# A change to a kernel

A Trainium2 kernel in raw Bass. Each change is traced through the code before it is run; then its result is given, and at the end why.

## The inputs

From the reference program:

~~~python
D_MODEL = 1024
BATCH = 1
SEQ = 2048
DEPTH = 1
CHUNK = 64
MEM_LEN = 256
D_CONV = 3 * D_MODEL // 8
CONV_K = 31
D_POOL = 3 * D_MODEL // 8
POOL_WINDOWS = (2, 4, 8, 16)
N_POOL_GROUPS = len(POOL_WINDOWS)
POOL_GROUP = D_POOL // N_POOL_GROUPS
D_MEM = D_MODEL - D_CONV - D_POOL
N_MEM_HEADS = 4
MEM_HEAD_DIM = D_MEM // N_MEM_HEADS
D_MIX = D_CONV + D_POOL + D_MEM
D_IN = 2 * D_CONV + D_POOL + D_MEM
D_FF = 11 * D_MODEL // 4
FFN_K = 3
LN_EPS = 1e-5
DEEPNORM_ALPHA = (2.0 * DEPTH) ** 0.25
DEEPNORM_BETA = (8.0 * DEPTH) ** -0.25
kernel_name = "hybrid_conv_pool_memxattn_deepnorm_encoder"
_drawn_inputs = setup_inputs
def setup_inputs(seed: int = 0) -> dict:
    key = jax.random.key(seed)
    ks = jax.random.split(key, 24)
    f32 = jnp.float32
    nrm = lambda k, shape, s: jax.random.normal(k, shape, f32) * s
    L = DEPTH
    return {
        "x": nrm(ks[0], (BATCH, SEQ, D_MODEL), 1.0),
        "mem": nrm(ks[1], (BATCH, MEM_LEN, D_MODEL), 1.0),
        "ln0_g": 1.0 + nrm(ks[2], (D_MODEL,), 0.02),
        "ln0_b": nrm(ks[3], (D_MODEL,), 0.02),
        "w_in": nrm(ks[4], (L, D_MODEL, D_IN), D_MODEL ** -0.5),
        "conv_w": nrm(ks[5], (L, CONV_K, D_CONV), CONV_K ** -0.5),
        "conv_b": nrm(ks[6], (L, D_CONV), 0.02),
        "conv_ln_g": 1.0 + nrm(ks[7], (L, D_CONV), 0.02),
        "conv_ln_b": nrm(ks[8], (L, D_CONV), 0.02),
        "pool_w": nrm(ks[9], (L, N_POOL_GROUPS, POOL_GROUP, POOL_GROUP), POOL_GROUP ** -0.5),
        "pool_scale": 1.0 + nrm(ks[10], (L, D_POOL), 0.1),
        "w_mk": nrm(ks[11], (L, D_MODEL, D_MEM), D_MODEL ** -0.5),
        "w_mv": nrm(ks[12], (L, D_MODEL, D_MEM), D_MODEL ** -0.5 * DEEPNORM_BETA),
        "w_out": nrm(ks[13], (L, D_MIX, D_MODEL), D_MIX ** -0.5 * DEEPNORM_BETA),
        "ln1_g": 1.0 + nrm(ks[14], (L, D_MODEL), 0.02),
        "ln1_b": nrm(ks[15], (L, D_MODEL), 0.02),
        "w_up": nrm(ks[16], (L, D_MODEL, 2 * D_FF), D_MODEL ** -0.5),
        "ffn_conv_w": nrm(ks[17], (L, FFN_K, 2 * D_FF), FFN_K ** -0.5),
        "ffn_conv_b": nrm(ks[18], (L, 2 * D_FF), 0.02),
        "w_down": nrm(ks[19], (L, D_FF, D_MODEL), D_FF ** -0.5 * DEEPNORM_BETA),
        "ln2_g": 1.0 + nrm(ks[20], (L, D_MODEL), 0.02),
        "ln2_b": nrm(ks[21], (L, D_MODEL), 0.02),
    }
def setup_inputs(seed=0):
    import zlib
    import numpy as np
    out = dict(_drawn_inputs(seed))
    spreads = {}
    factors = {'mem': 3.846,
     'ln0_g': 2.669,
     'ln0_b': 2.992,
     'conv_b': 7.414,
     'conv_ln_g': 40.429,
     'conv_ln_b': 44.094,
     'w_mk': 4.455,
     'w_mv': 3.731,
     'ln1_g': 2.757,
     'ln1_b': 2.748,
     'ffn_conv_b': 6.926,
     'ln2_g': 8.744,
     'ln2_b': 8.128}
    for name, (base, spread) in spreads.items():
        noise = np.random.default_rng([zlib.crc32(name.encode()), seed]).standard_normal(out[name].shape)
        drawn = base * np.exp(spread * noise) if base else spread * noise
        out[name] = __import__('jax').numpy.asarray(drawn.astype(out[name].dtype))
    for name, factor in factors.items():
        out[name] = (out[name] * factor).astype(out[name].dtype)
    return out
~~~

## The kernel

This version passes the check below. Parts that the changes do not touch are left out, as marked.

~~~python
import concourse.bass as bass
from concourse import mybir
from collections import namedtuple
from contextlib import ExitStack
F32 = mybir.dt.float32
F32R = mybir.dt.float32r
ACT = mybir.ActivationFunctionType
ALU = mybir.AluOpType
AX = mybir.AxisListType
P = 128
D = 1024
SEQ = 2048
# ... lines 13 to 22 left out
D_FF = 11 * D // 4
FFB = D_FF // P
# ... lines 25 to 37 left out
def rstd_on_pool(pool, st, half, step):
    n = step[1]
    pool.tensor_tensor(st[:, 13:14], st[:, 13:14], half[:, 1:2], ALU.add).then_inc(step[0], 1)
# ... lines 41 to 53 left out
def input_phase(nc, a, x0_d, mix_d, used):
    CH = 512
# ... lines 56 to 62 left out
    with ExitStack() as ctx:
# ... lines 64 to 88 left out
        st = sb("ln0_stats", [P, TT, 16])
# ... lines 90 to 157 left out
        def _(sp):
# ... lines 159 to 185 left out
            with sp.Fori(0, NCH - 2) as c:
# ... lines 187 to 192 left out
        def _(pool):
# ... lines 194 to 203 left out
            with pool.Fori(0, NCH) as c:
                rstds(c)
        @block.tensor
        def _(pe):
# ... lines 208 to 243 left out
            with pe.Fori(0, NCH - 1) as c:
# ... lines 245 to 253 left out
        def _(act):
# ... lines 255 to 310 left out
            with act.Fori(0, NCH - 1) as c:
# ... lines 312 to 326 left out
        def _(dve):
# ... lines 328 to 345 left out
            def affine(c, u):
                dve.wait_ge(x0_norm, c * TT + u + 1)
                link(dve.tensor_tensor(x0[:, u, :], x0[:, u, :], g_b[:, 0, :], ALU.mult))
                dve.tensor_tensor(x0[:, u, :], x0[:, u, :], g_b[:, 1, :], ALU.add).then_inc(x0_ready, 1)
# ... lines 350 to 357 left out
            def split_lo(c, n):
# ... lines 359 to 361 left out
                dve.tensor_tensor(xt_lo[part], tp[:, b, :].rearrange("p (k t) -> p k t", k=4), xt_hi[part].bitcast(F32), ALU.subtract).then_inc(lo_done, 1)
# ... lines 363 to 369 left out
            def last_tile_lo(c):
                dve.wait_ge(glt_hi_done, c + 1)
                dve.tensor_tensor(glt_lo[:, HALO:HALO + CH], vg[:, 0, DT, 0:CH], glt_hi[:, HALO:HALO + CH].bitcast(F32), ALU.subtract).then_inc(glt_lo_done, 1)
            def conv(c):
                done = [0] * DT
                for k in range(CONV_K):
# ... lines 376 to 379 left out
                    for t in range(DT):
                        src = glu[:, t, k:k + CH]
                        if k == 0:
                            ins = dve.tensor_scalar(conv_of(t), src, cw[:, t, 0:1], cb[:, t:t + 1], ALU.mult, ALU.add)
                        else:
                            dve.wait_ge(chain, done[t])
                            ins = dve.scalar_tensor_tensor(out=conv_of(t), in0=src, scalar=cw[:, t, k:k + 1], in1=conv_of(t), op0=ALU.mult, op1=ALU.add)
# ... lines 387 to 392 left out
            sums = (vg[:, 0, :, :], vg[:, 1, :, :])
            part = lambda x, t0, lo, hi: x[:, t0:CT, lo:hi]
            def pool_level(c, lvl):
# ... lines 396 to 401 left out
                src = pin[:, :, :] if lvl == 0 else sums[(lvl - 1) % 2]
                dst = sums[lvl % 2]
                link(dve.tensor_tensor(part(dst, t0, w - 1, L), part(src, t0, w - 1, L), part(src, t0, w - 1 - shift, L - shift), ALU.add))
                for t, p, n, ww in POOL_ROWS:
# ... lines 406 to 409 left out
                    last = dve.scalar_tensor_tensor(out=cp[r, 1, t * CH + PH:(t + 1) * CH], in0=dst[r, t, 2 * PH:], scalar=1.0 / w,
                                                    in1=pin[r, t, 2 * PH:], op0=ALU.mult, op1=ALU.subtract)
                return last
            def pool_end(last):
                link(last)
                link(dve.tensor_copy(rc[:, :, :], rw[:, :, :]))
                dve.tensor_tensor(cp[:, 1, :].rearrange("p (t s) -> p t s", t=CT)[:, :, 0:PH], ptmp[:, :, :], pin[:, :, PH:2 * PH], ALU.subtract).then_inc(pool_done, 1)
# ... lines 417 to 429 left out
            for n in range(2 * TT):
                split_lo(0, n)
                dve.wait_ge(win_hi, n + 1)
                dve.tensor_tensor(w_lo[:, n, :], landing[n % len(landing)], w_hi[:, n, :].bitcast(F32), ALU.subtract).then_inc(win_lo, 1)
# ... lines 434 to 441 left out
            dve.tensor_tensor(cwt_lo[:, :], cw[:, DT, :], cwt_hi[:, :].bitcast(F32), ALU.subtract).then_inc(taps_lo, 1)
# ... lines 443 to 445 left out
            with dve.Fori(0, NCH - 1) as c:
# ... lines 447 to 461 left out
def mixing_phase(nc, a, x0_d, mix_d, x1_d, xop_d, used):
    CH = 256
# ... lines 464 to 466 left out
    with ExitStack() as ctx:
# ... lines 468 to 496 left out
        st = sb("ln1_stats", [P, 2, 16])
# ... lines 498 to 589 left out
        def store_operands(sp, c):
            first = c * P
# ... lines 592 to 595 left out
            for j, src in slots:
                sp.dma_start(xop_d[bass.ds(first + j * NCH * P, P), :], src.rearrange("p k t -> p (k t)")).then_inc(xop_stored, 16)
# ... lines 598 to 602 left out
        def _(sp):
# ... lines 604 to 632 left out
            def turn_over(c, s, first=False, last=False):
                if not first:
# ... lines 635 to 641 left out
                if not first and not (isinstance(c, int) and c == 1):
                    store_operands(sp, c - 2)
                if not first:
                    load_x0(sp, c, 1)
            turn_over(0, 0, first=True)
            turn_over(1, 1)
            with sp.Fori(1, NCH // 2 - 1) as h:
# ... lines 649 to 661 left out
        def _(pool):
# ... lines 663 to 667 left out
            def operand_sums(c):
# ... lines 669 to 673 left out
                pool.tensor_tensor(xs[:, 0, :, :], up_b, low_b, ALU.subtract).then_inc(x1_sums, 1)
                pool.tensor_tensor(xs[:, 1, :, :], low_b, low_a, ALU.subtract).then_inc(x1_sums, 1)
                pool.wait_ge(x1_sums, n + 2)
                pool.tensor_tensor(xs[:, 2, :, :], up_b, xs[:, 1, :, :], ALU.subtract).then_inc(x1_sums, 1)
                pool.wait_ge(x1_sums, n + 3)
                pool.tensor_tensor(xs[:, 3, :, :], up_a, xs[:, 2, :, :], ALU.subtract).then_inc(x1_sums, 1)
            def rstds(c, before):
# ... lines 681 to 683 left out
                if before is not None:
# ... lines 685 to 691 left out
            with pool.Fori(1, NCH) as c:
# ... lines 693 to 695 left out
        def _(pe):
# ... lines 697 to 793 left out
            def chunk(c, s, before):
                def unit(n):
                    if before is not None:
# ... lines 797 to 810 left out
                if before is not None:
# ... lines 812 to 815 left out
            with pe.Fori(1, NCH // 2) as h:
# ... lines 817 to 827 left out
        def _(act):
# ... lines 829 to 903 left out
            def chunk(c, s, before, before2, after=True):
                if before2 is not None:
# ... lines 906 to 908 left out
                if after:
                    query_hi(c + 1, 1 - s)
                if before2 is not None:
# ... lines 912 to 915 left out
                if before is not None:
# ... lines 917 to 921 left out
                if before is not None:
# ... lines 923 to 935 left out
            with act.Fori(1, NCH // 2 - 1) as h:
# ... lines 937 to 939 left out
            chunk(NCH - 1, 1, NCH - 2, NCH - 3, after=False)
# ... lines 941 to 947 left out
        def _(dve):
# ... lines 949 to 956 left out
            def query_lo(c, s):
                dve.wait_ge(q_h, c + 1)
                dve.tensor_tensor(q_lo[:, :, :], mc[:, s, 2 * CT:KT, :], q_hi[:, :, :].bitcast(F32), ALU.subtract).then_inc(q_l, 1)
                link(dve.tensor_tensor(csum[:, 0, :], mc[:, s, 0, :], mc[:, s, 1, :], ALU.add))
                dve.tensor_tensor(csum[:, 0, :], csum[:, 0, :], mc[:, s, 2, :], ALU.add).then_inc(c_sum, 1)
            def pooled_lo(c, s):
                dve.wait_ge(p_h, c + 1)
                dve.tensor_tensor(mx_lo[:, s, CT:2 * CT, :], mc[:, s, CT:2 * CT, :], mx_hi[:, s, CT:2 * CT, :].bitcast(F32), ALU.subtract).then_inc(p_l, 1)
# ... lines 965 to 975 left out
            def deviations(c, s):
                dve.wait_ge(c_mean, c + 1)
                mean = ps_m[:, 0:CH].rearrange("p (o s) -> p o s", o=1).to_broadcast((P, CT, CH))
                dve.tensor_tensor(mc[:, s, 0:CT, :], mc[:, s, 0:CT, :], mean, ALU.subtract).then_inc(c_dev, 1)
            def square_sum(c):
                dve.wait_ge(c_sq, c + 1)
                link(dve.tensor_tensor(csum[:, 1, :], csq[:, 0, :], csq[:, 1, :], ALU.add))
                dve.tensor_tensor(csum[:, 1, :], csum[:, 1, :], csq[:, 2, :], ALU.add).then_inc(c_sum2, 1)
            def scale_conv(c, s):
                dve.wait_ge(c_std, c + 1)
                link(dve.reciprocal(crs[:, :], crs[:, :]))
                rstd = crs[:, :].rearrange("p (o s) -> p o s", o=1).to_broadcast((P, CT, CH))
                dve.tensor_tensor(mc[:, s, 0:CT, :], mc[:, s, 0:CT, :], rstd, ALU.mult).then_inc(c_scl, 1)
            def conv_lo(c, s):
                dve.wait_ge(c_hi, c + 1)
                dve.tensor_tensor(mx_lo[:, s, 0:CT, :], csq[:, :, :], mx_hi[:, s, 0:CT, :].bitcast(F32), ALU.subtract).then_inc(c_lo, 1)
            def turned_lo(c, u):
                for b in range(2):
                    dve.wait_ge(t_hi, 2 * (c * TT + u) + b + 1)
                    part = (slice(None), slice(4 * b, 4 * b + 4), slice(u * P, (u + 1) * P))
                    dve.tensor_tensor(pt_lo[part], ps_t[:, b, :].rearrange("p (k t) -> p k t", k=4), pt_hi[part].bitcast(F32), ALU.subtract).then_inc(t_lo, 1)
            def attn_lo(c, s):
                dve.wait_ge(o_hi, c + 1)
                dve.tensor_tensor(mx_lo[:, s, 2 * CT:KT, :], ps_o[:, :].rearrange("p (t s) -> p t s", t=QT), mx_hi[:, s, 2 * CT:KT, :].bitcast(F32), ALU.subtract).then_inc(o_lo, 1)
            def residual(c, n):
# ... lines 1001 to 1008 left out
                dve.scalar_tensor_tensor(out=r1[:, u, cols], in0=xr[:, u, cols], scalar=ALPHA, in1=ps_y[:, b, :], op0=ALU.mult, op1=ALU.add).then_inc(y_used, 1)
# ... lines 1010 to 1014 left out
            def affine(c, u):
                dve.wait_ge(ln_norm, c * TT + u + 1)
                link(dve.tensor_tensor(r1[:, u, :], r1[:, u, :], g_b[:, 0, :], ALU.mult))
                dve.tensor_tensor(r1[:, u, :], r1[:, u, :], g_b[:, 1, :], ALU.add).then_inc(x1_ready, 1)
# ... lines 1019 to 1022 left out
            def prep_low(lo, raw, hi, n):
                dve.wait_ge(prep_hi, n)
                dve.tensor_tensor(lo, raw, hi.bitcast(F32), ALU.subtract).then_inc(prep_lo, 1)
            def wout_lo(n):
                k = wo_order[n]
                dve.wait_ge(wo_h, n + 1)
                dve.tensor_tensor(wo_lo[:, k, :], wo_slot[n % len(wo_slot)], wo_hi[:, k, :].bitcast(F32), ALU.subtract).then_inc(wo_l, 1)
# ... lines 1030 to 1038 left out
            for t in range(QT):
                dve.wait_ge(prep_ev, t + 1)
                for h in range(2):
                    r = slice(h * HEAD_DIM, (h + 1) * HEAD_DIM)
                    dve.tensor_tensor(kt_lo[r, t, h, :], ps_s[r, t, 0:MEM], kt_hi[r, t, h, :].bitcast(F32), ALU.subtract).then_inc(kv_lo, 1)
# ... lines 1044 to 1046 left out
            for n in range(2 * CT):
# ... lines 1048 to 1051 left out
                dve.tensor_tensor(wo_lo[part], src, wo_hi[part].bitcast(F32), ALU.subtract).then_inc(fold_lo, 1)
            for t in range(MT):
                dve.wait_ge(prep_ev, QT + t + 1)
                for h in range(2):
# ... lines 1056 to 1059 left out
                    dve.tensor_tensor(dst, src, hi.bitcast(F32), ALU.subtract).then_inc(kv_lo, 1)
            dve.wait_ge(consts, 64)
            def chunk(c, s, before, before2, after=True):
                maxima(c, 0)
                deviations(c, s)
                if before2 is not None:
                    affine(before2, 1)
                normalise(c, 0)
                if before is not None:
# ... lines 1069 to 1071 left out
                if after:
                    query_lo(c + 1, 1 - s)
                normalise(c, 1)
                if before is not None:
# ... lines 1076 to 1079 left out
                if before is not None:
# ... lines 1081 to 1085 left out
                if before is not None:
# ... lines 1087 to 1094 left out
            with dve.Fori(1, NCH // 2 - 1) as h:
# ... lines 1096 to 1100 left out
            chunk(NCH - 1, 1, NCH - 2, NCH - 3, after=False)
# ... lines 1102 to 1111 left out
LEN = (FFB, FFB, SEQ // 256, SEQ // 256, SEQ // 256)
LOOPS = (((1, 10),), ((1, 3), (3, 10)), ((1, 3),), ((1, 3),), ())
BASE = (0, FFB, 2 * FFB, 2 * FFB + SEQ // 256, 2 * FFB + SEQ // 128)
BLOCKS = BASE[-1] + LEN[-1]
FIRST_PAIR = (0, 0, 0, 3, 7)
UP_STAGES = 2
LAST = len(LEN) - 1
Blk = namedtuple("Blk", "st i r")
def ffn_phase(nc, a, xop_d, x1_d, h_d, wdt_d, part_d, out):
    HT = SEQ // 2
    with ExitStack() as ctx:
# ... lines 1123 to 1127 left out
        sa_lo = sb("sta_lo", [P, 7, 4, P], F32R)
        raw = sb("sta_raw", [P, 2, 2048])
# ... lines 1130 to 1133 left out
        carry = sb("up_carry", [P, 2, FFB, 2])
        fw = sb("ffn_conv_w", [P, 2, FFB, 3])
        fb = sb("ffn_conv_b", [P, 2, FFB])
# ... lines 1137 to 1142 left out
        wt = stage[:, 2, :].rearrange("p (x c) -> p x c", c=256)
# ... lines 1144 to 1146 left out
        raw_in = [sem(f"sta_raw_loaded{i}") for i in range(2)]
        stage_in = [sem(f"mov_raw_loaded{i}") for i in range(3)]
        sta_hi = [sem(f"sta_hi_done{j}") for j in range(7)]
        sta_lo = [sem(f"sta_lo_done{j}") for j in range(7)]
        mov_hi_ok = sem("mov_hi_done")
        mov_lo_ok = sem("mov_lo_done")
        s_sum = sem("sta_sums_done")
# ... lines 1154 to 1169 left out
        wt_in = sem("wdown_loaded")
        wt_sum = sem("wdown_sums_done")
# ... lines 1172 to 1185 left out
        def num(b):
            return BASE[b.st] + b.i
        def at(b, n):
            return isinstance(b.i, int) and num(b) == n
        def past(b, n):
            return not isinstance(b.i, int) or num(b) >= n
        def opens(b):
            return isinstance(b.i, int) and b.i == 0 and b.st > 0
        def ends(b):
            return isinstance(b.i, int) and b.i == LEN[b.st] - 1 and b.st < LAST
        def walk(eng, body):
            for st, n in enumerate(LEN):
                before = Blk(st - 1, LEN[st - 1] - 1, 1) if st else None
                body(Blk(st, 0, 0), before, Blk(st, 1, 1))
                body(Blk(st, 1, 1), Blk(st, 0, 0), Blk(st, 2, 0))
                for lo, hi in LOOPS[st]:
                    with eng.Fori(lo, hi) as h:
                        body(Blk(st, h * 2, 0), Blk(st, h * 2 - 1, 1), Blk(st, h * 2 + 1, 1))
                        body(Blk(st, h * 2 + 1, 1), Blk(st, h * 2, 0), Blk(st, h * 2 + 2, 0))
                for i in range(2 if not LOOPS[st] else n - 2, n - 2):
                    body(Blk(st, i, i % 2), Blk(st, i - 1, (i - 1) % 2), Blk(st, i + 1, (i + 1) % 2))
                after = Blk(st + 1, 0, 0) if st < LAST else None
                body(Blk(st, n - 2, 0), Blk(st, n - 3, 1), Blk(st, n - 1, 1))
                body(Blk(st, n - 1, 1), Blk(st, n - 2, 0), after)
        def quadrant(b, row, col):
            m = PAIRS[b.st]
            if b.st < UP_STAGES:
                return raw[:, b.r, :].rearrange("p (w c k t) -> p w c k t", w=2, c=2, k=4)[:, row, col, :, :]
            return raw[:, b.r, 0:2 * m * 256].rearrange("p (m c e t) -> p e c m t", c=2, e=2, t=P)[:, row, col, :, :]
        def sums(b, n):
            return ss[:, n, 0:PAIRS[b.st] * P].rearrange("p (m t) -> p m t", t=P)
        def held(b, j):
            return (quadrant(b, 0, 0), quadrant(b, 1, 0), quadrant(b, 0, 0), quadrant(b, 0, 1),
                    sums(b, 0), sums(b, 1), quadrant(b, 1, 1))[j]
        def staged(st, j):
            slot, m = (7 * st + j) % 3, PAIRS[st]
            if st < UP_STAGES:
                return stage[:, slot, :].rearrange("p (q k t) -> p k q t", q=4, k=4)
            return stage[:, slot, 0:m * 512].rearrange("p (m c) -> p m c", c=512)
        def moving(x, st, j):
            if st < UP_STAGES:
                return x[:, j, :, :].rearrange("p k (q t) -> p k q t", q=4)
            return x[:, j, 0:PAIRS[st], :]
        def tokens(b, w, e):
            return ub[:, w, 2:2 + HT].rearrange("p (q e t) -> p e q t", e=2, t=P)[:, e, :, :]
        def bank(n):
            return ps[:, n, :].rearrange("p (q t) -> p q t", t=P)
        @block.sync
        def _(sp):
            def load_raw(b):
                if past(b, 2):
                    sp.wait_ge(sta_lo[6], num(b) - 1)
                if b.st < UP_STAGES:
                    for w in (GATE, VALUE):
                        sp.dma_start(raw[:, b.r, w * D:(w + 1) * D], a["w_up"][bass.ds((b.i + w * FFB) * P, P), :]).then_inc(raw_in[b.r], 16)
                    return
                if at(b, BASE[UP_STAGES]) or at(b, BASE[UP_STAGES] + 1):
                    sp.wait_ge(h_stored, 16 * (num(b) - 3))
                m, q = PAIRS[b.st], FIRST_PAIR[b.st]
                cols = bass.ds(b.i * 256, 256)
                dst = raw[:, b.r, 0:2 * m * 256].rearrange("p (f t) -> p f t", t=256)
                for f0, f1 in ((0, m), (m, 2 * m)):
                    src = h_d[(2 * q + f0) * P:(2 * q + f1) * P, cols].rearrange("(f p) t -> p f t", p=P)
                    sp.dma_start(dst[:, f0:f1, :], src).then_inc(raw_in[b.r], 16)
            def load_moving(st, j):
                n = 7 * st + j
                slot, m, q = n % 3, PAIRS[st], FIRST_PAIR[st]
                if n >= 3:
                    sp.wait_ge(mov_lo_ok, n - 2)
                if st < UP_STAGES:
                    src = xop_d[(j * 8 + st * 4) * P:(j * 8 + st * 4 + 4) * P, :].rearrange("(q p) c -> p q c", p=P)
                    dst = stage[:, slot, :].rearrange("p (q c) -> p q c", q=4)
                else:
                    dst = stage[:, slot, 0:m * 512].rearrange("p (m c) -> p m c", c=512)
                    if j in (0, 3, 5):
                        e, c = {0: (0, 0), 3: (1, 0), 5: (1, 1)}[j]
                        rows = a["w_down"][2 * q * P:2 * (q + m) * P, c * 512:(c + 1) * 512]
                        src = rows.rearrange("(m e p) c -> e p m c", e=2, p=P)[e]
                    else:
                        first = ((1, 2, 4, 6).index(j) * (FFB // 2) + q) * P
                        src = wdt_d[first:first + m * P, :].rearrange("(m p) c -> p m c", p=P)
                sp.dma_start(dst, src).then_inc(stage_in[slot], 16)
            def store_hidden(b):
                sp.wait_ge(h_mul, num(b) + 1)
                sp.dma_start(h_d[bass.ds(b.i * P, P), b.st * HT:(b.st + 1) * HT], cv[:, GATE, :]).then_inc(h_stored, 16)
            def load_wdown(q, c):
                if not (isinstance(q, int) and q == 0 and c == 0):
                    sp.wait_ge(wt_out, q * 128 + 64 * c)
                for e in range(2):
                    rows = a["w_down"][bass.ds((q * 2 + e) * P, P), :].rearrange("p (x c) -> p x c", x=2)
                    sp.dma_start(wt[:, 2 * e:2 * e + 2, :], rows[:, :, c * 256:(c + 1) * 256]).then_inc(wt_in, 16)
            def store_wdown_sums(q, c):
                sp.wait_ge(wt_sum, q * 8 + 4 * c + 4)
                for x, slot in enumerate((4, 5, 1, 2)):
                    sp.dma_start(wdt_d[bass.ds((q + x * (FFB // 2)) * P, P), c * 256:(c + 1) * 256], wt[:, slot, :]).then_inc(wt_out, 16)
            def load_y(b):
                src = x1_d if b.st == UP_STAGES else part_d
                sp.dma_start(yt[:, b.r, :, :], src[bass.ds(b.i * 256, 256), :].rearrange("(e p) d -> p e d", p=P)).then_inc(y_in[b.r], 16)
            def store_y(b):
                if b.st == LAST:
                    sp.wait_ge(y_tile, num(b) - BASE[LAST] + 1)
                else:
# ... lines 1288 to 1290 left out
                    sp.wait_ge(u4_added, num(b) - BASE[UP_STAGES] + 1)
                dst = out if b.st == LAST else part_d
                sp.dma_start(dst[bass.ds(b.i * 256, 256), :].rearrange("(e p) d -> p e d", p=P), yt[:, b.r, :, :]).then_inc(y_out, 16)
            def body(b, before, after, wdown=None):
# ... lines 1295 to 1297 left out
                if after is not None:
                    if not isinstance(b.i, int) or b.i + 2 < LEN[b.st]:
                        load_raw(Blk(b.st, b.i + 2, b.r))
                    elif b.st < LAST:
                        load_raw(Blk(b.st + 1, b.i + 2 - LEN[b.st], b.r))
                if wdown is not None:
                    load_wdown(wdown, b.r)
                if before is not None and before.st < UP_STAGES:
                    store_hidden(before)
                if b.st >= UP_STAGES:
                    if at(b, BASE[UP_STAGES]):
                        sp.wait_ge(h_stored, 16 * 2 * FFB)
                        load_y(b)
                    else:
                        store_y(before)
                        sp.wait_ge(y_out, 16 * (num(b) - BASE[UP_STAGES]))
                    if after is not None:
                        load_y(after)
                if opens(b) and b.st == LAST:
                    sp.wait_ge(mov_lo_ok, 7 * LAST + 5)
                    for n, v in enumerate((a["ln2_g"], a["ln2_b"])):
                        sp.dma_start(g_b[:, n, :], v.rearrange("(o n) -> o n", o=1).to_broadcast((P, D))).then_inc(gb_loaded, 16)
                if wdown is not None:
                    store_wdown_sums(wdown, b.r)
                if b.st < LAST and isinstance(b.i, int) and b.i == LEN[b.st] - 2:
                    for j in (0, 1, 2):
                        load_moving(b.st + 1, j)
                if ends(b):
                    for j in (3, 4):
                        load_moving(b.st + 1, j)
            load_raw(Blk(0, 0, 0))
            load_moving(0, 0)
            load_moving(0, 1)
            load_moving(0, 2)
            load_raw(Blk(0, 1, 1))
            sp.dma_start(fw[:, :, :, :], a["ffn_conv_w"]).then_inc(consts, 16)
            sp.dma_start(fb[:, :, :], a["ffn_conv_b"]).then_inc(consts, 16)
            for j in range(3, 7):
                load_moving(0, j)
            body(Blk(0, 0, 0), None, Blk(0, 1, 1))
            body(Blk(0, 1, 1), Blk(0, 0, 0), Blk(0, 2, 0))
            sp.wait_ge(mov_lo_ok, 6)
            body(Blk(0, 2, 0), Blk(0, 1, 1), Blk(0, 3, 1), wdown=0)
            body(Blk(0, 3, 1), Blk(0, 2, 0), Blk(0, 4, 0), wdown=0)
            with sp.Fori(2, 10) as h:
                body(Blk(0, h * 2, 0), Blk(0, h * 2 - 1, 1), Blk(0, h * 2 + 1, 1), wdown=h - 1)
                body(Blk(0, h * 2 + 1, 1), Blk(0, h * 2, 0), Blk(0, h * 2 + 2, 0), wdown=h - 1)
            sp.wait_ge(wt_out, 9 * 128)
            body(Blk(0, FFB - 2, 0), Blk(0, FFB - 3, 1), Blk(0, FFB - 1, 1))
            body(Blk(0, FFB - 1, 1), Blk(0, FFB - 2, 0), Blk(1, 0, 0))
            body(Blk(1, 0, 0), Blk(0, FFB - 1, 1), Blk(1, 1, 1))
            body(Blk(1, 1, 1), Blk(1, 0, 0), Blk(1, 2, 0))
            sp.wait_ge(mov_lo_ok, 12)
            with sp.Fori(1, 3) as h:
                body(Blk(1, h * 2, 0), Blk(1, h * 2 - 1, 1), Blk(1, h * 2 + 1, 1), wdown=h + 8)
                body(Blk(1, h * 2 + 1, 1), Blk(1, h * 2, 0), Blk(1, h * 2 + 2, 0), wdown=h + 8)
            sp.wait_ge(wt_out, 11 * 128)
            with sp.Fori(3, 10) as h:
                body(Blk(1, h * 2, 0), Blk(1, h * 2 - 1, 1), Blk(1, h * 2 + 1, 1))
                body(Blk(1, h * 2 + 1, 1), Blk(1, h * 2, 0), Blk(1, h * 2 + 2, 0))
            body(Blk(1, FFB - 2, 0), Blk(1, FFB - 3, 1), Blk(1, FFB - 1, 1))
            body(Blk(1, FFB - 1, 1), Blk(1, FFB - 2, 0), Blk(2, 0, 0))
            for st in range(UP_STAGES, LAST + 1):
                n = LEN[st]
                for i in range(n):
                    before = Blk(st, i - 1, (i - 1) % 2) if i else Blk(st - 1, LEN[st - 1] - 1, 1)
                    after = Blk(st, i + 1, (i + 1) % 2) if i < n - 1 else Blk(st + 1, 0, 0) if st < LAST else None
                    body(Blk(st, i, i % 2), before, after)
            store_y(Blk(LAST, LEN[LAST] - 1, 1))
            sp.wait_ge(y_out, 16 * (BLOCKS - BASE[UP_STAGES]))
        @block.gpsimd
        def _(pool):
# ... lines 1370 to 1393 stand in the diff
                m = PAIRS[b.st]
                pe.wait_ge(sta_lo[j], num(b) + 1)
                pe.wait_ge(mov_lo_ok, 7 * b.st + j + 1)
                for k in range(m):
                    pairs = exact_parts(sa_hi[:, j, k, :], sa_lo[:, j, k, :], mv_hi[:, j, k, :], mv_lo[:, j, k, :])
                    for i, (w, x) in enumerate(pairs):
                        last = pe.matmul(psum, w, x, start=(start and k == 0 and i == 0), stop=(stop and k == m - 1 and i == 2), skip_group_check=True)
                last.then_inc(prod[j], 1)
            def body(b, before, after):
                x, y, z = ps[:, b.r, :], ps[:, 2 + b.r, :], ps[:, 4 + b.r, :]
                if past(b, 2):
                    pe.wait_ge(c21, num(b) - 1)
                product(b, 1, z, True, True)
                pe.wait_ge(y_pre, num(b) + 1)
                product(b, 2, y, False, True)
                product(b, 3, x, False, True)
                pe.wait_ge(u2, num(b) + 1)
                product(b, 4, y, False, True)
                if after is not None:
                    if past(b, 1):
                        pe.wait_ge(c11, num(b))
                    product(after, 0, ps[:, after.r, :], True, True)
                pe.wait_ge(u4, num(b) + 1)
                product(b, 5, y, False, True)
                pe.wait_ge(c22, num(b) + 1)
                product(b, 6, z, False, True)
            pe.wait_ge(sta_lo[0], 1)
            pe.wait_ge(mov_lo_ok, 1)
            for n in (2, 3):
                pe.matmul(ps[:, n, :], sa_hi[:, 0, 0, :], mv_hi[:, 0, 0, :], start=True, stop=True)
            product(Blk(0, 0, 0), 0, ps[:, 0, :], True, True)
            walk(pe, body)
        @block.scalar
        def _(act):
            def hi(b, j):
                if j in (0, 3, 6):
                    act.wait_ge(raw_in[b.r], (num(b) - b.r) * 16 + 32)
                else:
                    act.wait_ge(s_sum, num(b) * 4 + {4: 1, 1: 2, 2: 3, 5: 4}[j])
                if past(b, 1):
                    act.wait_ge(prod[j], num(b))
                act.activation(sa_hi[:, j, 0:PAIRS[b.st], :], held(b, j), ACT.Copy).then_inc(sta_hi[j], 1)
            def moving_hi(st, j):
                n = 7 * st + j
                act.wait_ge(stage_in[n % 3], 16 * (n // 3 + 1))
                if st:
                    act.wait_ge(prod[j], BASE[st])
                act.activation(moving(mv_hi, st, j), staged(st, j), ACT.Copy).then_inc(mov_hi_ok, 1)
            def preset(b):
                act.wait_ge(prod[0], num(b) + 1)
                if past(b, 2):
                    act.wait_ge(c12, num(b) - 1)
                act.activation(ps[:, 2 + b.r, :], ps[:, b.r, :], ACT.Copy).then_inc(y_pre, 1)
            def keep_u2(b):
                act.wait_ge(prod[2], num(b) + 1)
                if past(b, 1):
                    act.wait_ge(c21, num(b))
                act.activation(u[:, 0, :], ps[:, 2 + b.r, :], ACT.Copy).then_inc(u2, 1)
            def keep_u4(b):
                act.wait_ge(prod[4], num(b) + 1)
                if b.st < UP_STAGES or at(b, BASE[UP_STAGES]):
                    if past(b, 1):
                        act.wait_ge(c22, num(b))
                else:
                    act.wait_ge(u4_added, num(b) - BASE[UP_STAGES])
                act.activation(u[:, 1, :], ps[:, 2 + b.r, :], ACT.Copy).then_inc(u4, 1)
            def up_c11(b):
                act.wait_ge(prod[3], num(b) + 1)
                if past(b, 1):
# ... lines 1463 to 1475 left out
            def first_tap(b, w):
                if w == GATE:
                    act.wait_ge(c12, num(b) + 1)
                    if past(b, 1):
                        act.wait_ge(h_stored, num(b) * 16)
                else:
                    act.wait_ge(c21, num(b) + 1)
                    if past(b, 1):
# ... lines 1484 to 1490 left out
            def body(b, before, after):
                was_up = before is not None and before.st < UP_STAGES
# ... lines 1493 to 1498 left out
                if opens(b):
                    moving_hi(b.st, 3)
                    moving_hi(b.st, 4)
                    if after is not None:
                        hi(after, 0)
                    hi(b, 5)
                    moving_hi(b.st, 5)
                    hi(b, 6)
                    moving_hi(b.st, 6)
                elif at(b, 0):
                    hi(b, 5)
                    moving_hi(0, 5)
                    hi(b, 6)
                    moving_hi(0, 6)
                    hi(after, 0)
                else:
                    hi(b, 6)
                    hi(b, 5)
                    if after is not None:
                        hi(after, 0)
                if ends(b):
                    moving_hi(b.st + 1, 0)
                if was_up:
                    first_tap(before, VALUE)
                keep_u2(b)
                if was_up:
                    silu(before)
                if b.st < UP_STAGES:
                    if b.st == 1:
                        restore_edge(b)
                    up_c11(b)
                keep_u4(b)
                if after is not None:
                    for j in (1, 2, 3, 4):
                        hi(after, j)
                if ends(b):
                    moving_hi(b.st + 1, 1)
                    moving_hi(b.st + 1, 2)
            first = Blk(0, 0, 0)
            act.wait_ge(zeroed, 1)
            act.wait_ge(consts, 32)
            for j in range(5):
                hi(first, j)
                moving_hi(0, j)
            walk(act, body)
        @block.vector
        def _(dve):
            def lo(b, j):
                dve.wait_ge(sta_hi[j], num(b) + 1)
                m = PAIRS[b.st]
                dve.tensor_tensor(sa_lo[:, j, 0:m, :], held(b, j), sa_hi[:, j, 0:m, :].bitcast(F32), ALU.subtract).then_inc(sta_lo[j], 1)
# ... lines 1550 to 1570 stand in the diff
                    dve.wait_ge(edge, num(b))
                dve.tensor_tensor(tokens(b, VALUE, 1), bank(4 + b.r), u[:, 1, :].rearrange("p (q t) -> p q t", t=P), ALU.add).then_inc(c22, 1)
            def up_c21(b):
                dve.wait_ge(prod[6], num(b) + 1)
                dve.tensor_tensor(tokens(b, VALUE, 0), bank(4 + b.r), u[:, 0, :].rearrange("p (q t) -> p q t", t=P), ALU.add).then_inc(c21, 1)
            def conv(b, w):
                dve.wait_ge(tap0[w], num(b) + 1)
                dve.scalar_tensor_tensor(out=cv[:, w, :], in0=ub[:, w, 1:1 + HT], scalar=fw[:, w, bass.ds(b.i, 1), 1],
                                         in1=cv[:, w, :], op0=ALU.mult, op1=ALU.add).then_inc(tap1[w], 1)
                dve.wait_ge(tap1[w], num(b) + 1)
                dve.scalar_tensor_tensor(out=cv[:, w, :], in0=ub[:, w, 2:2 + HT], scalar=fw[:, w, bass.ds(b.i, 1), 2],
                                         in1=cv[:, w, :], op0=ALU.mult, op1=ALU.add).then_inc(conv_done[w], 1)
            def gated(b):
                dve.wait_ge(silu_done, num(b) + 1)
                dve.wait_ge(conv_done[VALUE], num(b) + 1)
                dve.tensor_tensor(cv[:, GATE, :], cv[:, GATE, :], cv[:, VALUE, :], ALU.mult).then_inc(h_mul, 1)
            def first_addend(b, e, c, x):
                at_ = yt[:, b.r, e, c * 512:(c + 1) * 512]
                if b.st == UP_STAGES:
                    return dve.scalar_tensor_tensor(out=at_, in0=at_, scalar=ALPHA, in1=x, op0=ALU.mult, op1=ALU.add)
                return dve.tensor_tensor(at_, at_, x, ALU.add)
            def second_addend(b, e, c, x):
                at_ = yt[:, b.r, e, c * 512:(c + 1) * 512]
                return dve.tensor_tensor(at_, at_, x, ALU.add)
            def down_c22_product(b):
                dve.wait_ge(y_in[b.r], (num(b) - BASE[UP_STAGES] - b.r) * 8 + 16)
                dve.wait_ge(prod[1], num(b) + 1)
                first_addend(b, 1, 1, ps[:, 4 + b.r, :]).then_inc(c22, 1)
            def down_u2(b):
                dve.wait_ge(u2, num(b) + 1)
                first_addend(b, 1, 0, u[:, 0, :]).then_inc(y_half, 1)
            def down_c11(b):
                dve.wait_ge(prod[3], num(b) + 1)
                first_addend(b, 0, 0, ps[:, b.r, :]).then_inc(c11, 1)
            def down_u4(b):
                dve.wait_ge(u4, num(b) + 1)
                dve.wait_ge(c22, num(b) + 1)
                second_addend(b, 1, 1, u[:, 1, :]).then_inc(u4_added, 1)
            def down_c21(b):
                dve.wait_ge(prod[6], num(b) + 1)
                dve.wait_ge(y_half, num(b) - BASE[UP_STAGES] + 1)
                second_addend(b, 1, 0, ps[:, 4 + b.r, :]).then_inc(c21, 1)
            def down_c12(b):
                dve.wait_ge(prod[5], num(b) + 1)
                first_addend(b, 0, 1, ps[:, 2 + b.r, :]).then_inc(c12, 1)
            def statistics(b):
                dve.wait_ge(c11, num(b) + 1)
                dve.wait_ge(c12, num(b) + 1)
                dve.wait_ge(c21, num(b) + 1)
                dve.wait_ge(u4_added, num(b) - BASE[UP_STAGES] + 1)
                n = (num(b) - BASE[LAST]) * 2
# ... lines 1622 to 1627 left out
            def normalise(b):
                n = (num(b) - BASE[LAST]) * 2
                dve.wait_ge(gb_loaded, 32)
                for e in range(2):
                    dve.wait_ge(ln_rstd, n + e + 1)
                    dve.scalar_tensor_tensor(out=yt[:, b.r, e, :], in0=yt[:, b.r, e, :], scalar=lst[:, e, 12:13], in1=g_b[:, 0, :],
                                             op0=ALU.subtract, op1=ALU.mult).then_inc(ln_scaled, 1)
                for e in range(2):
                    dve.wait_ge(ln_scaled, n + e + 1)
                    ins = dve.scalar_tensor_tensor(out=yt[:, b.r, e, :], in0=yt[:, b.r, e, :], scalar=lst[:, e, 14:15], in1=g_b[:, 1, :],
                                                   op0=ALU.mult, op1=ALU.add)
                ins.then_inc(y_tile, 1)
            def finish(b):
                down_c21(b)
                down_c12(b)
                if b.st == LAST:
                    statistics(b)
            def body(b, before, after):
                was_up = before is not None and before.st < UP_STAGES
                was_down = before is not None and before.st >= UP_STAGES
                if was_up:
                    up_c21(before)
                if was_down:
                    finish(before)
                if opens(b):
                    moving_lo(b.st, 3)
                    moving_lo(b.st, 4)
                    if after is not None:
                        lo(after, 0)
                    lo(b, 5)
                    moving_lo(b.st, 5)
                    lo(b, 6)
                    moving_lo(b.st, 6)
                elif at(b, 0):
                    lo(b, 5)
                    moving_lo(0, 5)
                    lo(b, 6)
                    moving_lo(0, 6)
                    lo(after, 0)
                else:
                    lo(b, 6)
                    lo(b, 5)
                    if after is not None:
                        lo(after, 0)
                if ends(b):
                    moving_lo(b.st + 1, 0)
                if was_up:
# ... lines 1675 to 1682 stand in the diff
                        normalise(before)
                    down_u2(b)
                    down_c11(b)
                if after is not None:
                    lo(after, 1)
                    lo(after, 2)
                if b.st < UP_STAGES:
                    up_c22(b)
                else:
                    down_u4(b)
                if after is not None:
                    lo(after, 3)
                    lo(after, 4)
                if ends(b):
                    moving_lo(b.st + 1, 1)
                    moving_lo(b.st + 1, 2)
# ... lines 1699 to 1706 stand in the diff
            final = Blk(LAST, LEN[LAST] - 1, 1)
            finish(final)
            normalise(final)
def build(nc, a, out):
    x0_d = nc.dram_tensor("x0_scratch", (SEQ, D), F32).ap()
    mix_d = nc.dram_tensor("mix_scratch", (D, SEQ), F32).ap()
    x1_d = nc.dram_tensor("x1_scratch", (SEQ, D), F32).ap()
    xop_d = nc.dram_tensor("x1_operands", (2 * 7 * 4 * P, 512), F32).ap()
    h_d = nc.dram_tensor("hidden_scratch", (D_FF, SEQ), F32).ap()
    wdt_d = nc.dram_tensor("wdown_sums_scratch", (4 * (FFB // 2) * P, 512), F32).ap()
    part_d = nc.dram_tensor("y_scratch", (SEQ, D), F32).ap()
    used = []
    input_phase(nc, a, x0_d, mix_d, used)
    mixing_phase(nc, a, x0_d, mix_d, x1_d, xop_d, used)
    ffn_phase(nc, a, xop_d, x1_d, h_d, wdt_d, part_d, out)
def kernel(**inputs):
    import numpy as np
    import concourse.bacc as bacc
    from concourse.bass_utils import run_bass_kernel_spmd
    i = {n: np.asarray(v) for n, v in inputs.items()}
    def by_partition(v, tiles):
        return np.ascontiguousarray(np.moveaxis(v.reshape(tiles, P, *v.shape[1:]), 0, 1))
    laid = {
        "x": i["x"][0],
        "memT": i["mem"][0].T,
        "ln0_g": i["ln0_g"], "ln0_b": i["ln0_b"],
        "w_in": i["w_in"][0],
        "conv_w": by_partition(i["conv_w"][0].T, CT),
        "conv_b": by_partition(i["conv_b"][0], CT),
        "conv_ln_g": by_partition(i["conv_ln_g"][0], CT),
        "conv_ln_b": by_partition(i["conv_ln_b"][0], CT),
        "pool_wT": i["pool_w"][0].transpose(0, 2, 1),
        "pool_scale": by_partition(i["pool_scale"][0], CT),
        "w_mk": i["w_mk"][0], "w_mv": i["w_mv"][0], "w_out": i["w_out"][0],
        "ln1_g": i["ln1_g"][0], "ln1_b": i["ln1_b"][0],
        "w_up": i["w_up"][0].reshape(KT, P, 2 * FFB, P).transpose(2, 1, 0, 3).reshape(2 * FFB * P, D),
        "ffn_conv_w": by_partition(i["ffn_conv_w"][0].T, 2 * FFB).reshape(P, 2, FFB, 3),
        "ffn_conv_b": by_partition(i["ffn_conv_b"][0], 2 * FFB).reshape(P, 2, FFB),
        "w_down": i["w_down"][0],
        "ln2_g": i["ln2_g"][0], "ln2_b": i["ln2_b"][0],
    }
    nc = bacc.Bacc("TRN2", target_bir_lowering=False, num_devices=1)
    arrays, a = {}, {}
    for name, v in laid.items():
        v = np.ascontiguousarray(v)
        arrays[f"in_{name}"] = v
        a[name] = nc.dram_tensor(f"in_{name}", v.shape, mybir.dt.from_np(v.dtype), kind="ExternalInput").ap()
# ... lines 1754 to 1757 left out
~~~

## The check

Each version is built for the chip and then run in the instruction-level simulator with its race detector on. The run must end, and the outputs must be finite and agree with the reference within bounds. A version can fail by a data race, a semaphore race, a deadlock, NaN or inf, wrong values, a read of memory that it has not written, or a refusal by the build. The simulator fills memory that was never written with NaN and refuses most reads of bytes that still belong to an earlier tile.

## Change 1, to the kernel above

~~~diff
--- before.py
+++ after.py
@@ -1370,24 +1370,63 @@
             pool.memset(half[:, 0:1], -0.5).then_inc(half_ok, 1)
             pool.memset(half[:, 1:2], EPS).then_inc(half_ok, 1)
             pool.wait_ge(half_ok, 2)
-            with pool.Fori(0, FFB // 2) as q:
-                for c in range(2):
-                    n = q * 8 + 4 * c
-                    pool.wait_ge(wt_in, q * 64 + 32 * c + 32)
-                    pool.tensor_tensor(wt[:, 4, :], wt[:, 3, :], wt[:, 1, :], ALU.subtract).then_inc(wt_sum, 1)
-                    pool.wait_ge(wt_sum, n + 1)
-                    pool.tensor_tensor(wt[:, 1, :], wt[:, 1, :], wt[:, 0, :], ALU.subtract).then_inc(wt_sum, 1)
-                    pool.wait_ge(wt_sum, n + 2)
-                    pool.tensor_tensor(wt[:, 5, :], wt[:, 3, :], wt[:, 1, :], ALU.subtract).then_inc(wt_sum, 1)
-                    pool.wait_ge(wt_sum, n + 3)
-                    pool.tensor_tensor(wt[:, 2, :], wt[:, 2, :], wt[:, 5, :], ALU.subtract).then_inc(wt_sum, 1)
-            with pool.Fori(0, LEN[LAST]) as c:
+            def held_sums(b):
+                n = num(b) * 4
+                a11, a12, a21, a22 = quadrant(b, 0, 0), quadrant(b, 0, 1), quadrant(b, 1, 0), quadrant(b, 1, 1)
+                pool.wait_ge(raw_in[b.r], (num(b) - b.r) * 16 + 32)
+                if past(b, 1):
+                    pool.wait_ge(sta_lo[4], num(b))
+                    pool.wait_ge(sta_lo[5], num(b))
+                pool.tensor_tensor(sums(b, 0), a21, a22, ALU.add).then_inc(s_sum, 1)
+                pool.wait_ge(s_sum, n + 1)
+                pool.tensor_tensor(a21, a11, a21, ALU.subtract).then_inc(s_sum, 1)
+                pool.wait_ge(s_sum, n + 2)
+                pool.wait_ge(sta_lo[0], num(b) + 1)
+                pool.tensor_tensor(a11, sums(b, 0), a11, ALU.subtract).then_inc(s_sum, 1)
+                pool.wait_ge(s_sum, n + 3)
+                pool.tensor_tensor(sums(b, 1), a12, a11, ALU.subtract).then_inc(s_sum, 1)
+            def wdown_sums(q, c):
+                n = q * 8 + 4 * c
+                pool.wait_ge(wt_in, q * 64 + 32 * c + 32)
+                pool.tensor_tensor(wt[:, 4, :], wt[:, 3, :], wt[:, 1, :], ALU.subtract).then_inc(wt_sum, 1)
+                pool.wait_ge(wt_sum, n + 1)
+                pool.tensor_tensor(wt[:, 1, :], wt[:, 1, :], wt[:, 0, :], ALU.subtract).then_inc(wt_sum, 1)
+                pool.wait_ge(wt_sum, n + 2)
+                pool.tensor_tensor(wt[:, 5, :], wt[:, 3, :], wt[:, 1, :], ALU.subtract).then_inc(wt_sum, 1)
+                pool.wait_ge(wt_sum, n + 3)
+                pool.tensor_tensor(wt[:, 2, :], wt[:, 2, :], wt[:, 5, :], ALU.subtract).then_inc(wt_sum, 1)
+            def rstd(b):
                 for e in range(2):
-                    n = c * 2 + e
+                    n = (num(b) - BASE[LAST]) * 2 + e
                     pool.wait_ge(ln_var, n + 1)
                     pool.tensor_tensor(lst[:, e, 13:14], lst[:, e, 13:14], half[:, 1:2], ALU.add).then_inc(pool_step, 1)
                     pool.wait_ge(pool_step, n + 1)
                     pool.tensor_tensor(lst[:, e, 14:15], lst[:, e, 13:14], half[:, 0:1], ALU.pow).then_inc(ln_rstd, 1)
+            def pair(st, h, wdown=None):
+                for r in range(2):
+                    held_sums(Blk(st, h * 2 + 1 + r, 1 - r))
+                    if wdown is not None:
+                        wdown_sums(wdown, r)
+            held_sums(Blk(0, 0, 0))
+            held_sums(Blk(0, 1, 1))
+            held_sums(Blk(0, 2, 0))
+            with pool.Fori(1, 10) as h:
+                pair(0, h, h - 1)
+            held_sums(Blk(0, FFB - 1, 1))
+            for i in range(3):
+                held_sums(Blk(1, i, i % 2))
+            with pool.Fori(1, 3) as h:
+                pair(1, h, h + 8)
+            with pool.Fori(3, 10) as h:
+                pair(1, h)
+            held_sums(Blk(1, FFB - 1, 1))
+            for st in range(UP_STAGES, LAST + 1):
+                for i in range(LEN[st]):
+                    held_sums(Blk(st, i, i % 2))
+                    if st == LAST and i >= 2:
+                        rstd(Blk(LAST, i - 2, i % 2))
+            rstd(Blk(LAST, LEN[LAST] - 2, 0))
+            rstd(Blk(LAST, LEN[LAST] - 1, 1))
         @block.tensor
         def _(pe):
             def product(b, j, psum, start, stop):
@@ -1550,21 +1589,6 @@
             def moving_lo(st, j):
                 dve.wait_ge(mov_hi_ok, 7 * st + j + 1)
                 dve.tensor_tensor(moving(mv_lo, st, j), staged(st, j), moving(mv_hi, st, j).bitcast(F32), ALU.subtract).then_inc(mov_lo_ok, 1)
-            def held_sums(b):
-                n = num(b) * 4
-                a11, a12, a21, a22 = quadrant(b, 0, 0), quadrant(b, 0, 1), quadrant(b, 1, 0), quadrant(b, 1, 1)
-                dve.wait_ge(raw_in[b.r], (num(b) - b.r) * 16 + 32)
-                if past(b, 1):
-                    dve.wait_ge(sta_lo[4], num(b))
-                    dve.wait_ge(sta_lo[5], num(b))
-                dve.tensor_tensor(sums(b, 0), a21, a22, ALU.add).then_inc(s_sum, 1)
-                dve.wait_ge(s_sum, n + 1)
-                dve.tensor_tensor(a21, a11, a21, ALU.subtract).then_inc(s_sum, 1)
-                dve.wait_ge(s_sum, n + 2)
-                dve.wait_ge(sta_lo[0], num(b) + 1)
-                dve.tensor_tensor(a11, sums(b, 0), a11, ALU.subtract).then_inc(s_sum, 1)
-                dve.wait_ge(s_sum, n + 3)
-                dve.tensor_tensor(sums(b, 1), a12, a11, ALU.subtract).then_inc(s_sum, 1)
             def up_c22(b):
                 dve.wait_ge(u4, num(b) + 1)
                 if b.st == 0 and past(b, 1):
@@ -1675,8 +1699,6 @@
                     conv(before, GATE)
                     conv(before, VALUE)
                     gated(before)
-                if after is not None:
-                    held_sums(after)
                 if b.st >= UP_STAGES:
                     down_c22_product(b)
                     if before.st == LAST:
@@ -1699,8 +1721,6 @@
             first = Blk(0, 0, 0)
             dve.memset(ub[:, :, 0:2], 0.0).then_inc(zeroed, 1)
             for j in range(5):
-                if j == 1:
-                    held_sums(first)
                 lo(first, j)
                 moving_lo(0, j)
             walk(dve, body)
~~~

### Trace

1. The diff, hunk by hunk.
   - Pool block: `held_sums` moves in (buffers `raw`, `ss`; semaphores `raw_in`, `sta_lo[0]`, `sta_lo[4]`, `sta_lo[5]`, `s_sum`). The two Fori loops become functions `wdown_sums` and `rstd`, and `pair` plus unrolled calls set a new Pool order.
   - Vector block: the definition of `held_sums` goes.
   - Vector `body`: `held_sums(after)` goes from between `gated(before)` and `down_c22_product(b)`.
   - Vector start: `held_sums(first)` before `lo(first, 1)` goes.

2. Legality. The operands are `raw` and `ss`, SBUF float32, rank 3 views. `s_sum` is incremented by one engine, formerly Vector, now Pool. GpSimd does elementwise adds and no PSUM is touched. Each core handles its own partitions, and every dependent step waits on `s_sum`. Legal.

3. Are all blocks covered once? FFB = 22. Stage 0: blocks 0, 1, 2, then h = 1..9 gives 2h+1 and 2h+2, so 3,4 up to 19,20, then 21. Stage 1: 0..2, h = 1,2 gives 3..6, h = 3..9 gives 7..20, then 21. Stages 2 to 4: 8 each. Parity: 2h+1 takes r = 1 and 2h+2 takes r = 0, which is `1 - r`. For block 3, n = 12 and the waits are 13, 14, 15; the four increments follow 12 from blocks 0 to 2. Counts agree.

4. Are `wdown_sums` counts right? Stage 0 gives q = h-1 = 0..8, stage 1 gives h+8 = 9, 10. SP loads q = 0 in bodies 2, 3, q = 1..8 in its loop h = 2..9, then 9, 10. Eleven on both sides, c = 0 then 1.

5. Can SP and Pool block each other? SP body 2 ends in `store_wdown_sums(0, 0)`, waiting `wt_sum` >= 4. Pool reaches that after `held_sums` of block 3, which needs raw 3 (loaded in SP body 1), `sta_lo[4]` and `sta_lo[5]` >= 3, and `sta_lo[0]` >= 4. The last comes from `lo(after, 0)` in Vector body 2, which needs `hi(3, 0)` on ACT and `prod[0]` >= 3 from PE body 1. None needs a later SP line. Middle trip h = 5: block 11 needs raw 11 from SP body 9, and SP body 10 waits on q = 4, c = 0, with the same shape. Last stage-0 trip, h = 9: block 20 needs raw 20 from SP body 18, and SP body 19 issues q = 8, c = 1. No cycle.

6. Does `rstd` come too late for `normalise`? Vector body i-1 in the last stage runs `finish(i-2)`, then `lo(i-1, 6)`, `lo(i-1, 5)`, `lo(i, 0)`, then `normalise(i-2)`. Pool runs `held_sums(i)` and then `rstd(i-2)`. `held_sums(i)` needs `sta_lo[5]` for i-1, `sta_lo[0]` for i and raw i from the start of SP body i-2. Both Vector lines precede `normalise`. For i = 2, n = 0; for i = 7, block 5; then 6 and 7. No cycle.

7. Does the start hang? ACT `hi(first, 1)` waits `s_sum` >= 2, which Pool gives after raw 0 arrives. Step three needs `sta_lo[0]` >= 1, and `lo(first, 0)` is first in the Vector loop. Then `s_sum` reaches 4. Block 1 needs `sta_lo[5]` >= 1 and `sta_lo[0]` >= 2, both in Vector body 0. It flows.

8. Read-after-write for the consumers: `hi` waits `s_sum` at {4:1, 1:2, 2:3, 5:4}, and each `lo` waits the matching `sta_hi`. The writes of `a21`, `a11` and both sums therefore reach ACT and Vector in order. The overwrite of `a11` waits `sta_lo[0]`, which follows ACT's own read. The next block's overwrite of `ss` waits `sta_lo[4]` and `sta_lo[5]`. Those close.

9. Who holds back the reload of `raw`? `load_raw(b)` has `sp.wait_ge(sta_lo[6], num(b) - 1)`. Block 3 reuses `raw[:, 1, :]` of block 1 and waits `sta_lo[6]` >= 2, that is `lo(1, 6)`. Does this imply that Pool's last step for block 1, `sums(b, 1) = a12 - a11`, has read `a11` and `a12`? Formerly that instruction sat on the Vector queue ahead of `lo(1, 6)`. The Trainium skill's PSUM page calls the VectorE queue strict FIFO. Now it is on Pool, so a semaphore chain is needed.

10. The chain for block 1. Only `hi(b, 5)` waits `s_sum` = num*4+4 = 8. In `body` for an ordinary block ACT runs `hi(b, 6)` and then `hi(b, 5)`, and Vector runs `lo(b, 6)` and then `lo(b, 5)`. `hi(1, 6)` waits `raw_in` and `prod[6]` >= 1 only. Earlier ACT work is `hi(1, 1..4)`, whose largest `s_sum` wait is 7. `prod[6]` >= 1 belongs to block 0, whose product 5 carries only `s_sum` 4. So `sta_lo[6]` = 2 proves `s_sum` >= 7, not 8.

11. Another route through SP or Pool? SP body 1 issues `load_raw` of block 3 before `store_hidden(0)`, and no `wdown` work has begun. Pool's next block (2) would prove the step only through a wait on its later increments, and none of block 2's is needed by `lo(1, 6)`. The printed SP lines hold no wait on `s_sum`. Three lines at the head of SP `body` are left out; the diff leaves them alone.

12. Do the bytes overlap? In the up stages `quadrant` takes row 0 from `raw[:, r, 0:1024]`, and both `a11` and `a12` are row 0. The GATE DMA of block 3 writes `raw[:, 1, 0:1024]`. It meets Pool's read of both operands.

13. Is it general? Block 0 escapes, since `at(b, 0)` puts `hi(b, 5)` before `hi(b, 6)`, and `opens(b)` does the same for each stage's first block. During `wdown` trips whose previous body is a `wdown` trip too, the SP wait on `wt_sum` in that previous body comes after Pool's `held_sums`, which covers those blocks. Block 1 has no such cover, nor have stage 1 blocks well past the last `wdown`, such as 12: `store_hidden` proves `h_mul` only.

14. Weighing. No deadlock, count error or illegal operand was found. The missing order between Pool's fourth step (`s_sum` 8) and the DMA of block 3 is there on every schedule as a missing edge, though the step would usually finish in time and the values would be right. A detector that follows ordering should report it at the first reload after block 1. The forecast is a data race on `raw`.

Verdict before the run: it fails with a data race (chance of passing: 14 in 100).

### Result

The version failed with a data race.

~~~text
RaceCondition: Single-core race (core 0)
WRITE(sta_raw) without proper synchronization with prior op READ(sta_raw) which is Pool instruction #156, but this WRITE is only synchronized with Pool instructions through #155. The current op is SDMA packets on HWDGE queue of SP (qSPDynamicHW) engines 0,1,2,3,4,5,6,7,8,9,10,11,12,13,14,15 (#193 on engine 0).
Prior Instruction I-5722 :  PL TensorTensor wait:S[sta_sums_done]>=7 out=[dt.float32@sta_sums_set+512:[[1024, 128], [1, 512]]] in=[dt.float32@sta_raw_set+2560:[[4096, 128], [1, 512]], dt.float32@sta_raw_set+2048:[[4096, 128], [1, 512]]] op=AluOpType.subtract  update:S[sta_sums_done]++1
Current Instruction I-4956 :  SP DMACopy wait:S[sta_lo_done6]>=2 out=[dt.float32@sta_raw_set+2048:[[4096, 128], [1, 1024]]] in=[dt.float32@in_w_up_set+393216:[[1024, 128], [1, 1024]]] queue=qSPDynamicHW mode=Copy oob_is_err=True cce_op=AluOpType.bypass single_packet=False ant_dge_precooked=True  update:S[sta_raw_loaded1]+=16
~~~

## Trying a fix

Steps 9 to 12 found it: I-5722 is block 1's fourth `held_sums` step, which makes `s_sum` 8, and I-4956 is block 3's GATE load, held only by `sta_lo[6]` >= 2. `load_raw` must itself await `s_sum` for block `num(b) - 2`, on every reload.

~~~diff
--- before.py
+++ after.py
@@ -1236,4 +1236,5 @@
                 if past(b, 2):
                     sp.wait_ge(sta_lo[6], num(b) - 1)
+                    sp.wait_ge(s_sum, num(b) * 4 - 4)
                 if b.st < UP_STAGES:
                     for w in (GATE, VALUE):
~~~

For block 3 the new count is 8, reached only by Pool's fourth step of block 1, so both halves follow its reads. Later `s_sum` increments follow through `sta_lo[5]`, so the wait should not race. A cycle is the new risk: before `held_sums(i)` Pool needs only `wdown` loads issued in SP body i-2 or earlier, or `rstd(i-3)`, so none appears. A second fault hidden by this one remains possible. Chance of passing: 88 in 100.

The patched version passed the check.

The run confirms that one wait ends the reported race and brings no deadlock in the simulator; the patched version was not run on a chip. It cures the fault and keeps Pool's new order. Nothing sound is given up for the GATE load, since it overwrites what the fourth step reads. The VALUE load of the up stages touches only row 1, which that step does not read, but it is issued behind the GATE load and so is held by the same wait. The printed lines show no second place to mend.

## Why change 1 failed

The rule is that an overwrite must be ordered after the last read, and the Trainium skill's overview says that the engines synchronize only through semaphores. Before the change the fourth step stood on the Vector queue ahead of the block's `lo(b, 6)`, so `sta_lo[6]` covered it. Moving the step to Pool removed that order. A chip is exposed too: a late Pool read would take block 3's weights into `sums(b, 1)` (not run).

The trace in hindsight. The trace's forecast was right. Steps 9 and 10 decided it, and step 12's byte range matches the message. Step 14's "would usually finish in time" is a guess about timing that no run shows. Step 11 noted left-out lines at the head of SP `body`; the message settles that they give no order for this pair. Step 13's exposure of later blocks such as 12 of stage 1 was not shown by a run of its own, but the repair's wait covers them as well. The patched version keeps the new Pool order, so its pass agrees with the no-deadlock findings of steps 5 to 7.

To carry over. When a step moves from one engine to another, find each buffer reload that relied on its old queue position, and check that the reload is now ordered, by a semaphore chain, after the last moved instruction that touches the reloaded bytes, and not merely after an instruction before it.
